# A change to a kernel

A Trainium2 kernel in raw Bass. Each change is traced through the code before it is run; then its result is given, and at the end why.

## The inputs

From the reference program:

~~~python
D_MODEL = 1024
BATCH = 1
SEQ = 512
DEPTH = 1
DEC_BATCH = 8
DEC_SEQ = 8
PAST_LEN = 4096
PAGE_SIZE = 128
D_INNER = 2 * D_MODEL
SSD_HEAD_DIM = 64
SSD_HEADS = D_INNER // SSD_HEAD_DIM
SSD_GROUPS = 4
HEADS_PER_GROUP = SSD_HEADS // SSD_GROUPS
D_STATE = 128
D_CONV = 4
CONV_DIM = D_INNER + 2 * SSD_GROUPS * D_STATE
SSD_CHUNK = 128
MLA_HEADS = 8
Q_LORA = D_MODEL // 4
KV_LORA = D_MODEL // 4
QK_NOPE = 128
ROPE_DIM = 64
V_HEAD = 128
ROPE_THETA = 10000.0
ATTN_SCALE = (QK_NOPE + ROPE_DIM) ** -0.5
Q_BLOCK = 128
N_EXPERTS = 32
TOP_K = 4
D_FF = D_MODEL
SWIGLU_ALPHA = 1.702
SWIGLU_LIMIT = 7.0
MOE_BLOCK = 128
DN_ALPHA = (2 * DEPTH) ** 0.25
DN_BETA = (8 * DEPTH) ** -0.25
LN_EPS = 1e-5
RMS_EPS = 1e-6
IN_SIZES = (Q_LORA, KV_LORA, ROPE_DIM, D_INNER, CONV_DIM, SSD_HEADS, D_MODEL, D_MODEL)
IN_SPLITS = tuple(int(s) for s in np.cumsum(IN_SIZES)[:-1])
D_IN_TOTAL = int(sum(IN_SIZES))
kernel_name = 'hybrid_ssd_mla_moe_deepnorm_step'
~~~

The reference program's inputs, by name, type and shape:

~~~text
x_prompt: float32 [1, 512, 1024]
x_sample: float32 [8, 8, 1024]
cache_kv_latent: float32 [1, 320, 128, 256]
cache_k_rope: float32 [1, 320, 128, 64]
state_ssm: float32 [1, 8, 32, 64, 128]
state_conv: float32 [1, 8, 3, 3072]
page_table: int32 [8, 32]
w_in: float32 [1, 1024, 7776]
ssd_conv_w: float32 [1, 4, 3072]
ssd_conv_b: float32 [1, 3072]
ssd_dt_bias: float32 [1, 32]
ssd_a_log: float32 [1, 32]
ssd_d: float32 [1, 32]
ssd_norm_g: float32 [1, 2048]
mla_q_norm_g: float32 [1, 256]
w_q_b: float32 [1, 256, 1536]
mla_kv_norm_g: float32 [1, 256]
w_kv_b: float32 [1, 256, 2048]
w_branch_a: float32 [1, 2048, 1024]
w_branch_b: float32 [1, 1024, 1024]
w_out: float32 [1, 1024, 1024]
ln1_g: float32 [1, 1024]
ln1_b: float32 [1, 1024]
router_w: float32 [1, 1024, 32]
router_b: float32 [1, 32]
exp_w_gu: float32 [1, 32, 1024, 2048]
exp_b_gu: float32 [1, 32, 2048]
exp_w_down: float32 [1, 32, 1024, 1024]
exp_b_down: float32 [1, 32, 1024]
ln2_g: float32 [1, 1024]
ln2_b: float32 [1, 1024]
~~~

## The kernel

This version passes the check below. Parts that the changes do not touch are left out, as marked.

~~~python
import math
from contextlib import ExitStack, contextmanager
import numpy as np
import concourse.bass as bass
from concourse import mybir
F32 = mybir.dt.float32
F32R = mybir.dt.float32r
I32 = mybir.dt.int32
U32 = mybir.dt.uint32
ALU = mybir.AluOpType
ACT = mybir.ActivationFunctionType
AX = mybir.AxisListType.X
P = 128
D = 1024
SEQ = 512
NSEQ, TS = 8, 8
NS = NSEQ * TS
T = SEQ + NS
NT = 5
ROWS = [P, P, P, P, NS]
KD = D // P
# ... lines 22 to 24 left out
HEADS, NOPE, ROPE, VH = 8, 128, 64, 128
QL = KVL = 256
QH = NOPE + ROPE
DI = 2048
G, HG, PD, NST = 4, 8, 64, 128
SH = G * HG
GW = HG * PD
# ... lines 32 to 49 left out
C_Q, C_KV, C_KR, C_Z = 0, QL, QL + KVL, QL + KVL + ROPE
C_X = C_Z + DI
C_DT = C_X + CONV
C_GA = C_DT + SH
# ... lines 54 to 123 left out
def signals(nc, stage):
    made = []
    def make(name):
        made.append(nc.alloc_semaphore(f"{stage}_{name}"))
        return made[-1]
    yield make
    nc.clear_and_free_semaphores(made)
    nc.all_engine_barrier()
def token_dram(prompt, sample, i):
    return prompt[P * i:P * (i + 1), :] if i < NT - 1 else sample
def stage_latents(nc, io, sb):
# ... lines 135 to 137 left out
    with ExitStack() as ctx:
        sem = ctx.enter_context(signals(nc, "latents"))
        buf = lambda n, s: ctx.enter_context(nc.sbuf_tensor(n, s, F32))
# ... lines 141 to 151 left out
        banks = ctx.enter_context(nc.psum_tensor("banks", [P, 8, 512], F32))
        page_in, paged, next_in = sem("page_in"), sem("paged"), sem("next_in")
        const_in, dt_in, g_in = sem("const_in"), sem("dt_in"), sem("g_in")
        w_in_ = [sem(f"w_in{c}") for c in range(CHUNKS)]
# ... lines 156 to 162 left out
        with nc.Block() as block:
            @block.sync
            def _(sp):
# ... lines 166 to 169 left out
                for c in range(CHUNKS):
                    ks = slice(PER_CHUNK * c, PER_CHUNK * (c + 1))
                    sp.dma_start(w_all[:, ks, 0:C_Z], w_view[:, ks, 0:C_Z]).then_inc(w_in_[c], 16)
                    if c == 0:
                        sp.dma_start(w_all[:, :, C_Z:N_ALL], w_view[:, :, C_DT:C_GA]).then_inc(dt_in, 16)
# ... lines 175 to 324 left out
def stage_prompt_attention(nc, io, sb):
    with ExitStack() as ctx:
        sem = ctx.enter_context(signals(nc, "prompt_attention"))
        buf = lambda n, s: ctx.enter_context(nc.sbuf_tensor(n, s, F32))
# ... lines 329 to 343 left out
        banks = ctx.enter_context(nc.psum_tensor("banks2", [P, 8, 512], F32))
# ... lines 345 to 355 left out
        with nc.Block() as block:
# ... lines 357 to 456 left out
            def _(act):
# ... lines 458 to 474 left out
                for a in range(2):
                    act.activation(kr_hi[a * ROPE:(a + 1) * ROPE], sb.krT[:, 0:SEQ], ACT.Copy).then_inc(kr_high, 1)
# ... lines 477 to 502 left out
            def _(dve):
# ... lines 504 to 533 left out
                for a in range(2):
                    dve.tensor_tensor(kr_lo[a * ROPE:(a + 1) * ROPE], sb.krT[:, 0:SEQ], kr_hi[0:ROPE].bitcast(F32), ALU.subtract).then_inc(kr_low, 1)
# ... lines 536 to 563 left out
def stage_sample_attention(nc, io, sb):
# ... lines 565 to 572 left out
    with ExitStack() as ctx:
        sem = ctx.enter_context(signals(nc, "sample_attention"))
        buf = lambda n, s: ctx.enter_context(nc.sbuf_tensor(n, s, F32))
# ... lines 576 to 605 left out
        banks = ctx.enter_context(nc.psum_tensor("banks3", [P, 8, 512], F32))
# ... lines 607 to 610 left out
        p_ready, p_out = [sem("p_ready0"), sem("p_ready1")], [sem("p_out0"), sem("p_out1")]
# ... lines 612 to 614 left out
        summed, merged, shifted, weighed, o_turned, ol_out, val_in = (sem(n) for n in (
# ... lines 616 to 618 left out
        with nc.Block() as block:
# ... lines 620 to 647 left out
            def _(pe):
# ... lines 649 to 655 left out
                def turn(n):
                    b, half = step(n)
                    pe.wait_ge(expd, n + 1)
                    for g in range(2):
                        if n >= 1:
                            pe.wait_ge(p_out[g], n)
# ... lines 662 to 685 left out
                def values(n):
# ... lines 687 to 689 left out
                    for k in range(BLK):
                        if k % 4 == 0:
                            pe.wait_ge(p_out[k // 4], n + 1)
# ... lines 693 to 713 left out
            def _(act):
                def copies(n):
# ... lines 716 to 718 left out
                    for g in range(2):
                        act.wait_ge(p_ready[g], n + 1)
                        act.activation(probT[:, n % 2, 4 * g:4 * g + 4, :], banks[:, 4 + g, :].rearrange("p (k n) -> p k n", k=4),
                                       ACT.Copy).then_inc(p_out[g], 1)
# ... lines 723 to 741 left out
                act.wait_ge(merged, 3)
                act.activation(share[:], share[:], ACT.Exp).then_inc(merged, 1)
                act.wait_ge(merged, 8)
# ... lines 745 to 752 left out
            def _(dve):
# ... lines 754 to 819 left out
                ins.then_inc(merged, 1)
                dve.wait_ge(merged, 1)
                dve.tensor_tensor(top[:, :, 0:1], stat[:, :, 0:1], other[:, :, 0:1], ALU.min).then_inc(merged, 1)
                dve.wait_ge(merged, 2)
                dve.tensor_tensor(share[:, :, 0:1], top[:, :, 0:1], stat[:, :, 0:1], ALU.subtract)
                dve.tensor_tensor(share[:, :, 1:2], top[:, :, 0:1], other[:, :, 0:1], ALU.subtract).then_inc(merged, 1)
                dve.wait_ge(merged, 4)
                dve.tensor_tensor(share2[:, :, 0:1], share[:, :, 0:1], stat[:, :, 1:2], ALU.mult)
                dve.tensor_tensor(share2[:, :, 1:2], share[:, :, 1:2], other[:, :, 1:2], ALU.mult).then_inc(merged, 1)
                dve.wait_ge(merged, 5)
                dve.tensor_tensor(top[:, :, 1:2], share2[:, :, 0:1], share2[:, :, 1:2], ALU.add).then_inc(merged, 1)
                dve.wait_ge(merged, 6)
                dve.reciprocal(top[:, :, 1:2], top[:, :, 1:2]).then_inc(merged, 1)
                dve.wait_ge(merged, 7)
                dve.tensor_tensor(share2[:, :, 0:1], share[:, :, 0:1], top[:, :, 1:2], ALU.mult).then_inc(merged, 1)
                dve.wait_ge(merged, 8)
# ... lines 836 to 845 left out
def stage_merge(nc, io, sb, gate_col, w, x_of, nk, tag):
    with ExitStack() as ctx:
        sem = ctx.enter_context(signals(nc, "merge" + tag))
        buf = lambda n, s, d=F32: ctx.enter_context(nc.sbuf_tensor(n + tag, s, d))
        ns = nk
        w_raw = buf("w_raw", [P, KD + ns, P])
        w_hi, w_lo = buf("w_mhi", [P, 2, KD + ns, P], F32R), buf("w_mlo", [P, 2, KD + ns, P], F32R)
        x_hi, x_lo = buf("x_mhi", [P, KD, T], F32R), buf("x_mlo", [P, KD, T], F32R)
        y_hi, y_lo = buf("y_mhi", [P, nk, T], F32R), buf("y_mlo", [P, nk, T], F32R)
        sig = buf("sig", [P, 2, T])
        banks = ctx.enter_context(nc.psum_tensor("banks" + tag, [P, 8, 512], F32))
        w_in_, y_w_in, gate_low = sem("w_in"), sem("y_w_in"), sem("gate_low")
        gate_high = sem("gate_high")
        w_high, w_low, t_high, t_low = sem("w_high"), sem("w_low"), sem("t_high"), sem("t_low")
        o_ready, o_out = sem("o_ready"), sem("o_out")
        gate_ready, y_ready, sig_out, prod_out = sem("gate_ready"), sem("y_ready"), sem("sig_out"), sem("prod_out")
# ... lines 862 to 865 left out
        with nc.Block() as block:
            @block.sync
            def _(sp):
                for m in range(n_m):
                    if m >= 1:
                        sp.wait_ge(w_low, m)
                    sp.dma_start(w_raw[:, 0:KD, :], gate_view[:, :, gate_col + m * P:gate_col + (m + 1) * P]).then_inc(w_in_, 16)
                    sp.dma_start(w_raw[:, KD:KD + ns, :], w_view[:, :, m * P:(m + 1) * P]).then_inc(y_w_in, 16)
            @block.tensor
            def _(pe):
# ... lines 876 to 893 left out
                for m in range(n_m):
# ... lines 895 to 897 left out
                    else:
                        pe.wait_ge(w_low, m + 1)
                    if m >= 2:
                        pe.wait_ge(sig_out, m - 1)
                        pe.wait_ge(prod_out, m - 1)
                    products(m, 0, KD, x_hi, x_lo, b).then_inc(gate_ready, 1)
                    if m == 0:
                        pe.wait_ge(w_low, 1)
                    products(m, KD, nk, y_hi, y_lo, b + 2).then_inc(y_ready, 1)
            @block.scalar
            def _(act):
                def high(m):
# ... lines 910 to 913 left out
                    act.activation(w_hi[:, m % 2], w_raw[:], ACT.Copy).then_inc(w_high, 1)
# ... lines 915 to 917 left out
                act.activation(w_hi[:, 0, 0:KD], w_raw[:, 0:KD], ACT.Copy).then_inc(gate_high, 1)
                act.wait_ge(y_w_in, 16)
                act.activation(w_hi[:, 0, KD:KD + ns], w_raw[:, KD:KD + ns], ACT.Copy).then_inc(w_high, 1)
# ... lines 921 to 924 left out
                for m in range(n_m):
# ... lines 926 to 929 left out
                    if m >= 2:
                        act.wait_ge(prod_out, m - 1)
                    act.activation(sig[:, m % 2, :].rearrange("p (a n) -> p a n", a=2), banks[:, b:b + 2, 0:H2], ACT.Sigmoid).then_inc(sig_out, 1)
            @block.vector
            def _(dve):
                def low(m):
                    dve.wait_ge(w_high, m + 1)
                    dve.tensor_tensor(w_lo[:, m % 2], w_raw[:], w_hi[:, m % 2].bitcast(F32), ALU.subtract).then_inc(w_low, 1)
# ... lines 938 to 941 left out
                for j in range(KD):
                    tile_low(j)
                    dve.wait_ge(o_ready, j + 1)
                    dve.tensor_copy(sb.oT[:, j, SEQ:T], banks[:, 4 + j % 4, 0:NS]).then_inc(o_out, 1)
                dve.wait_ge(gate_high, 1)
                dve.tensor_tensor(w_lo[:, 0, 0:KD], w_raw[:, 0:KD], w_hi[:, 0, 0:KD].bitcast(F32), ALU.subtract).then_inc(gate_low, 1)
                dve.wait_ge(w_high, 1)
                dve.tensor_tensor(w_lo[:, 0, KD:KD + ns], w_raw[:, KD:KD + ns], w_hi[:, 0, KD:KD + ns].bitcast(F32), ALU.subtract).then_inc(w_low, 1)
# ... lines 950 to 952 left out
                for m in range(n_m):
                    b = 4 * (m % 2)
                    if 1 <= m < n_m - 1:
                        low(m + 1)
                    dve.wait_ge(y_ready, m + 1)
# ... lines 958 to 993 stand in the diff
                    p, m = divmod(u, NM)
                    pe.wait_ge(w_low, u + 1)
                    if 4 <= u < NM + 4:
                        pe.wait_ge(sig_out, u - 3)
                    elif u >= NM + 4:
                        pe.wait_ge(prod_out, u - NM - 3)
                    for k in range(KD):
# ... lines 1001 to 1003 left out
                        for wp, parts in ((w_hi, (hi_of(t), lo_of(t))), (w_lo, (hi_of(t),))):
                            for n, part in enumerate(parts):
                                for piece in range(2):
                                    mm = pe.matmul(bank_of(u)[:, piece], wp[:, u % NW, k, :], part[:, piece * H2:(piece + 1) * H2],
                                                   start=(k == 0 and wp is w_hi and n == 0), stop=(k == KD - 1 and wp is w_lo))
                    mm.then_inc(w_used, 1)
            @block.scalar
            def _(act):
                def high(u):
                    act.wait_ge(raw_in[u % NR], 16 * (u // NR + 1))
                    if u >= NW:
                        act.wait_ge(w_used, u - NW + 1)
                    act.activation(w_hi[:, u % NW], w_raw[:, u % NR], ACT.Copy).then_inc(w_high, 1)
                def tile_high(t):
                    if t == 2 * KD:
                        act.wait_ge(w_used, NM)
# ... lines 1020 to 1026 stand in the diff
                    if u % NM < 4 and u < 2 * NM:
                        for j in range(2):
                            tile_high(KD * (u // NM + 1) + 2 * (u % NM) + j)
                    if u + NW < NU:
                        high(u + NW)
                    if u < NM:
                        act.wait_ge(w_used, u + 1)
                        act.activation(in_two(sig[:, u, :]), bank_of(u), ACT.Sigmoid).then_inc(sig_out, 1)
            @block.vector
            def _(dve):
                def low(u):
                    dve.wait_ge(w_high, u + 1)
# ... lines 1039 to 1048 stand in the diff
                    if u % NM < 4 and u < 2 * NM:
                        for j in range(2):
                            tile_low(KD * (u // NM + 1) + 2 * (u % NM) + j)
                    if u + NW < NU:
                        low(u + NW)
                    if u >= NM:
                        v, m = u - NM, u % NM
                        dve.wait_ge(w_used, u + 1)
                        dve.wait_ge(sig_out, m + 1)
                        if v >= 1:
                            dve.wait_ge(merged, v)
                        dve.tensor_tensor(in_two(prod[:]), bank_of(u), in_two(sig[:, m, :]), ALU.mult).then_inc(prod_out, 1)
                        dve.wait_ge(prod_out, v + 1)
                        dve.tensor_tensor(sb.mergedT[:, m, :], sb.mergedT[:, m, :], prod[:], ALU.add).then_inc(merged, 1)
def stage_conv(nc, io, sb):
    NR = NSEQ * (KC - 1) + KC + 1
    NO = (KC - 1) * (1 + NSEQ)
    LP = SEQ + KC - 1
    LS = TS + KC - 1
    with ExitStack() as ctx:
        sem = ctx.enter_context(signals(nc, "conv"))
        buf = lambda n, s: ctx.enter_context(nc.sbuf_tensor(n, s, F32))
        CW = 256
        NC = CONV // CW
        w = buf("w_x", [P, KD, CW])
        w_hi, w_lo = (ctx.enter_context(nc.sbuf_tensor(n, [P, 2, KD, CW], F32R)) for n in ("wx_hi", "wx_lo"))
        x_hi, x_lo = (ctx.enter_context(nc.sbuf_tensor(n, [P, KD, T], F32R)) for n in ("xc_hi", "xc_lo"))
        small = buf("small", [NR, CONV])
        smallT = buf("smallT", [P, NCT, NR])
        pre = buf("pre", [P, 3, LP + NSEQ * LS])
        acc = buf("acc", [P, 2, T])
        lastT = buf("lastT", [P, NCT, NO])
        last = small[0:NO, :]
        banks = ctx.enter_context(nc.psum_tensor("banks5", [P, 8, 512], F32))
        small_in, w_in_, first_in = sem("small_in"), sem("w_x_in"), [sem("first_in0"), sem("first_in1")]
        first_high, first_low = sem("first_high"), sem("first_low")
        x_high, x_low, w_high, w_low = sem("x_high"), sem("x_low"), sem("w_high"), sem("w_low")
# ... lines 1086 to 1090 left out
        w_view = io.w_in.rearrange("(k p) n -> p k n", p=P)
        sample = lambda slot: pre[:, slot, LP:].rearrange("p (b t) -> p b t", b=NSEQ)
        with nc.Block() as block:
            @block.sync
            def _(sp):
# ... lines 1096 to 1099 left out
                sp.dma_start(small[B0:NR, :], io.conv_b).then_inc(small_in, 16)
                for c in range(1, NC):
                    sp.wait_ge(w_low, c)
# ... lines 1103 to 1111 left out
            def _(pe):
# ... lines 1113 to 1116 left out
                for m in range(NCT):
                    c, b, at = m // 2, 2 * (m % 3), (m % 2) * P
                    if m >= 1:
                        pe.wait_ge(w_low, c + 1)
# ... lines 1121 to 1140 left out
            def _(act):
# ... lines 1142 to 1144 left out
                def high(c):
# ... lines 1146 to 1148 left out
                    act.activation(w_hi[:, c % 2], w[:], ACT.Copy).then_inc(w_high, 1)
                for k in range(KD):
                    act.activation(x_hi[:, k, :], sb.xT[:, k, :], ACT.Copy).then_inc(x_high, 1)
                for j in range(2):
                    act.wait_ge(first_in[j], 16)
                    act.activation(w_hi[:, 0, 4 * j:4 * j + 4], w[:, 4 * j:4 * j + 4], ACT.Copy).then_inc(first_high, 1)
# ... lines 1155 to 1172 left out
            def _(dve):
                def low(c):
                    dve.wait_ge(w_high, c + 1)
                    dve.tensor_tensor(w_lo[:, c % 2], w[:], w_hi[:, c % 2].bitcast(F32), ALU.subtract).then_inc(w_low, 1)
                for k in range(KD):
                    dve.wait_ge(x_high, k + 1)
                    dve.tensor_tensor(x_lo[:, k, :], sb.xT[:, k, :], x_hi[:, k, :].bitcast(F32), ALU.subtract).then_inc(x_low, 1)
                for j in range(2):
                    dve.wait_ge(first_high, j + 1)
                    dve.tensor_tensor(w_lo[:, 0, 4 * j:4 * j + 4], w[:, 4 * j:4 * j + 4], w_hi[:, 0, 4 * j:4 * j + 4].bitcast(F32), ALU.subtract).then_inc(first_low, 1)
                dve.wait_ge(first_low, 2)
                dve.sem_inc(w_low, 1)
# ... lines 1185 to 1187 left out
                dve.tensor_copy(smallT[:, PER:NCT, :], banks[:, 7, 0:(NCT - PER) * NR].rearrange("p (m r) -> p m r", m=NCT - PER)).then_inc(small_out, 1)
                dve.wait_ge(small_out, 1)
                dve.wait_ge(zeroed, 1)
                for m in range(NCT):
# ... lines 1192 to 1201 left out
                    ap, as_ = acc[:, m % 2, 0:SEQ], acc[:, m % 2, SEQ:T].rearrange("p (b t) -> p b t", b=NSEQ)
                    for k in range(KC):
                        wk = smallT[:, m, W0 + k:W0 + k + 1]
                        xp, xs = pre[:, s, k:k + SEQ], sample(s)[:, :, k:k + TS]
# ... lines 1206 to 1214 left out
                    dve.tensor_copy(lastT[:, m, 0:KC - 1], pre[:, s, SEQ:LP])
                    dve.tensor_copy(lastT[:, m, KC - 1:NO].rearrange("p (b k) -> p b k", b=NSEQ), sample(s)[:, :, TS:LS]).then_inc(kept, 1)
                for u in range(NCT // 4):
                    dve.wait_ge(last_ready, u + 1)
                    dve.tensor_copy(last[:, u * 512:(u + 1) * 512], banks[0:NO, u, :]).then_inc(last_out, 1)
def stage_ssd(nc, io, sb):
    with ExitStack() as ctx:
# ... lines 1222 to 1234 stand in the diff
        cb = buf("cb", [P, P])
        dec = buf("dec", [P, 3, HG, P])
        xdt, xend, xd = buf("xdt", [P, 2, GW]), buf("xend", [P, 2, GW]), buf("xd", [P, 2, GW])
        y = buf("y", [P, 2, GW])
        off = buf("off", [P, GW])
        zs = buf("zs", [P, GW])
        junk = zs
        ssq = buf("ssq6", [P, 2])
        stT = buf("stT", [NST, GW])
# ... lines 1244 to 1257 stand in the diff
        scaled, of_seq, z_ready, z_out, y_ready, y_step, gated, squared, rooted, inverse, normed = (sem(n) for n in (
            "x_scaled", "of_seq", "z_ready", "z_out", "y_ready", "y_step", "gated", "squared6", "rooted6", "inverse", "normed6"))
        yt_ready, yt_out, st_ready, st_step, st_new = (sem(n) for n in ("yt_ready", "yt_out", "st_ready", "st_step", "st_new"))
        hT_ready, hT_out, hT_out2, off_part, fin_ready, fin_out, hs_ready, hs_out = (sem(n) for n in (
            "hT_ready", "hT_out", "hT_out2", "off_part", "fin_ready", "fin_out", "hs_ready", "hs_out"))
# ... lines 1263 to 1267 left out
        z_view = io.w_in.rearrange("(k p) n -> p k n", p=P)
        tri = lambda i, n: K[0:n, K_TRI:K_TRI + n] if i < 4 else K[0:n, K_BTRI:K_BTRI + n]
        with nc.Block() as block:
            @block.sync
            def _(sp):
# ... lines 1273 to 1279 stand in the diff
                        sp.dma_start(h0[:, q], io.ssm[:, at:at + P, :].rearrange("b p n -> p b n")).then_inc(h_in, 16)
                def decays(k):
                    g, i = unit(k)
                    n = ROWS[i]
                    at = i * SH + g * HG
# ... lines 1285 to 1291 stand in the diff
                        sp.dma_start(io.o_ssms[:, at:at + P, :].rearrange("b p n -> p b n"), h0[:, q]).then_inc(h_out, 16)
                def norm_gains(g):
                    sp.dma_start(gn[:, g % 2], io.gn[:, g * GW:(g + 1) * GW].broadcast_to((P, GW))).then_inc(gn_in[g % 2], 16)
                z_weights(0)
                sp.wait_ge(rows_out, 1)
# ... lines 1297 to 1305 left out
                for k in range(N):
# ... lines 1307 to 1310 left out
                    if i == NT - 1:
                        new_states(g)
                        if g + 1 < G:
                            sp.wait_ge(h_out, 64 * (g + 1))
                            old_states(g + 1)
                    if i == 0 and 1 <= g < G - 1:
                        sp.wait_ge(z_ready, NT * g)
# ... lines 1318 to 1325 stand in the diff
                pool.wait_ge(vec_in, 48)
                for k in range(N):
                    g, i = unit(k)
                    n = ROWS[i]
                    pool.wait_ge(xs_out, k + 1)
# ... lines 1331 to 1337 left out
                    if i == NT - 1:
                        if g >= 1:
                            pool.wait_ge(st_ready, NT * g)
                        pool.tensor_tensor(c_of.rearrange("p (a b) x -> p a b x", a=2),
                                           sb.xbcT[:, 20 + g, SEQ:T].rearrange("p (a x) -> p a x", a=2).unsqueeze(2).broadcast_to((P, 2, 4, 32)),
# ... lines 1343 to 1345 left out
                        pool.tensor_tensor(b_of[:], b_t[0:NS, k % 2, :].unsqueeze(1).broadcast_to((NS, 4, NST)),
                                           K[0:NS, K_BMOD:K_BMOD + 4].unsqueeze(2).broadcast_to((NS, 4, NST)), ALU.mult).then_inc(of_seq, 1)
                        pool.wait_ge(e_out, g + 1)
                        for j in range(4):
                            pool.wait_ge(hT_ready, 4 * g + j + 1)
                            for b in (j, j + 4):
                                ins = pool.tensor_tensor(h0[:, :, b, :], h0[:, :, b, :], e_seq[:, :, b:b + 1].broadcast_to((P, 4, NST)), ALU.mult)
                            ins.then_inc(aged, 1)
            @block.tensor
            def _(pe):
# ... lines 1356 to 1391 left out
                def gate(k):
                    g, i = unit(k)
                    n = ROWS[i]
                    pe.wait_ge(wz_in[g % 2], 16 * (g // 2 + 1))
                    if k >= 1:
                        pe.wait_ge(z_out, k)
# ... lines 1398 to 1409 stand in the diff
                    n = ROWS[i]
                    at = slice(P * i, P * i + n)
                    pe.wait_ge(w_out, k + 1)
                    pe.wait_ge(scaled, k + 1)
                    if k >= 1:
# ... lines 1415 to 1417 left out
                    if i < NT - 1:
# ... lines 1419 to 1422 left out
                        pe.matmul(banks[0:NST, 6, :], b_t[0:n, k % 2, :], xend[0:n, k % 2, :], start=True, stop=True).then_inc(st_ready, 1)
# ... lines 1424 to 1428 left out
                    pe.wait_ge(h_in, 64 * (g + 1))
                    pe.wait_ge(of_seq, g + 1)
                    def turn_states(j):
                        if j == 0 and g >= 1:
                            pe.wait_ge(hs_out, 8 * g)
                        elif j == 1:
                            pe.wait_ge(fin_out, g + 1)
# ... lines 1436 to 1439 left out
                        for a, b in enumerate((j, j + 4)):
                            for q in range(4):
                                mm = pe.transpose(banks[:, (2, 6)[j % 2] + a, q * P:(q + 1) * P], h0[:, q, b, :], K[:, K_ID:K_ID + P])
# ... lines 1443 to 1494 left out
            def _(act):
# ... lines 1496 to 1509 left out
                for k in range(N + 2):
# ... lines 1511 to 1519 left out
                    if 1 <= k <= N:
# ... lines 1521 to 1523 left out
                        act.wait_ge(z_ready, j + 1)
                        if j >= 1:
                            act.wait_ge(gated, j)
                        if i == NT - 1:
                            for c in range(2):
                                ins = act.activation(zs[0:n, c * (GW // 2):(c + 1) * (GW // 2)], banks[64 * c:64 * (c + 1), 7, 0:GW // 2], ACT.Silu)
# ... lines 1530 to 1538 left out
                                       ACT.Copy).then_inc(yt_out, 1)
                    if 1 <= k <= N:
                        j = k - 1
                        g, i = unit(j)
                        n = ROWS[i]
                        if i == NT - 1:
# ... lines 1545 to 1551 stand in the diff
                                    act.wait_ge(off_part, 3 * g + m - 1)
                                elif g >= 1:
                                    act.wait_ge(y_ready, NT * g)
                                act.activation(h0T[:, 2 * (m % 2), :], banks[:, (2, 6)[m % 2], :], ACT.Copy).then_inc(hT_out, 1)
                        act.wait_ge(gated, j + 1)
# ... lines 1557 to 1562 left out
            def _(dve):
# ... lines 1564 to 1611 left out
                for k in range(N + 1):
# ... lines 1613 to 1637 left out
                    if k >= 1:
# ... lines 1639 to 1675 left out
                        dve.tensor_scalar(ssq[0:n, 1:2], ssq[0:n, 0:1], 1.0 / GW, RMS_EPS, ALU.mult, ALU.add).then_inc(mean_ready, 1)
# ... lines 1677 to 1687 left out
def expert_room(sb, w_more):
    room = sb.mergedT[:].rearrange("p k t -> p (k t)")
# ... lines 1690 to 1699 left out
def stage_choose(nc, io, sb):
    with ExitStack() as ctx:
        sem = ctx.enter_context(signals(nc, "choose"))
        buf = lambda n, s, d=F32: ctx.enter_context(nc.sbuf_tensor(n, s, d))
        K = sb.const
        h, w_raw, w_hi, w_lo = sb.h, sb.w_raw, sb.w_hi, sb.w_lo
        room = sb.xT[:].rearrange("p k t -> p (k t)")
# ... lines 1707 to 1720 left out
        flag, pos, over, before = buf("flag", [E, 4]), buf("pos", [E, 4]), buf("over", [E, 2]), buf("before", [E, 2])
# ... lines 1722 to 1729 left out
        banks = ctx.enter_context(nc.psum_tensor("banks7", [P, 8, 512], F32))
        w_in_, first_in = [sem(f"w_in{q}") for q in range(4)], [sem(f"first_in{s}") for s in range(AHEAD)]
# ... lines 1732 to 1745 left out
        with nc.Block() as block:
            @block.sync
            def _(sp):
                for q in range(4):
                    sp.dma_start(w_raw[q], io.wo[2 * P * q:2 * P * (q + 1), :].rearrange("(c p) n -> p c n", p=P)).then_inc(w_in_[q], 16)
                for i in range(NT):
                    sp.dma_start(h[0:ROWS[i], i, :], token_dram(io.xp, io.xs, i)).then_inc(x_in, 16)
                sp.dma_start(g_b, io.g1.broadcast_to((P, D))).then_inc(gb_in, 16)
                sp.dma_start(b_b, io.b1.broadcast_to((P, D))).then_inc(gb_in, 16)
                sp.dma_start(wr[:], io.wr.rearrange("(k p) n -> p k n", p=P)).then_inc(wr_in, 16)
                sp.dma_start(br[:], io.br.broadcast_to((P, E))).then_inc(wr_in, 16)
                for p0 in (0, E):
                    sp.dma_start(b_raw[p0:p0 + E, 0:2 * FF], io.bgu).then_inc(b_in, 16)
                    sp.dma_start(b_raw[p0:p0 + E, 2 * FF:3 * D], io.bdn).then_inc(b_in, 16)
# ... lines 1760 to 1763 left out
                for rows in (io.y_sum, io.h_rows):
                    sp.dma_start(rows[T:T + P].rearrange("r (q n) -> r q n", n=ZW),
                                 zero.unsqueeze(1).broadcast_to((P, D // ZW, ZW))).then_inc(cleared, 16)
                for s in range(AHEAD):
                    sp.wait_ge(wo_low, s + 1)
                    sp.dma_start(w_raw[s], weight_slot(io, 0, s)).then_inc(first_in[s], 16)
# ... lines 1770 to 1779 left out
            def _(pool):
# ... lines 1781 to 1783 left out
                pool.tensor_scalar(empty[:, :, 0], K[0:E, K_IOTA:K_IOTA + P], float(T), None, ALU.add).then_inc(zeroed, 1)
                pool.wait_ge(zeroed, 3)
                pool.wait_ge(wo_low, 4)
                pool.tensor_copy(sb.b_all[2 * E:P], K[2 * E:P, K_STRICT:K_STRICT + 1].broadcast_to((P - 2 * E, 3 * D))).then_inc(b_low, 1)
# ... lines 1788 to 1886 left out
            def _(act):
                def merged_high(i):
                    n = ROWS[i]
                    act.activation(part_of(i)[0][:, :, 0:n], sb.mergedT[:, :, P * i:P * i + n], ACT.Copy).then_inc(m_high, 1)
                def out_high(q):
                    act.wait_ge(w_in_[q], 16)
                    act.activation(w_hi[:, q], w_raw[q], ACT.Copy).then_inc(wo_high, 1)
                def expert_high(s):
                    act.wait_ge(first_in[s], 16)
                    act.activation(w_hi[:, s], w_raw[s], ACT.Copy).then_inc(exp_high, 1)
# ... lines 1897 to 1946 left out
            def _(dve):
# ... lines 1948 to 1952 left out
                def merged_low(i):
# ... lines 1954 to 1956 left out
                    dve.tensor_tensor(lo[:, :, 0:n], sb.mergedT[:, :, P * i:P * i + n], hi[:, :, 0:n].bitcast(F32), ALU.subtract).then_inc(m_low, 1)
                def out_low(q):
                    dve.wait_ge(wo_high, q + 1)
                    dve.tensor_tensor(w_lo[:, q], w_raw[q], w_hi[:, q].bitcast(F32), ALU.subtract).then_inc(wo_low, 1)
# ... lines 1961 to 2001 left out
                dve.tensor_tensor(w_lo[:, 0], w_raw[0], w_hi[:, 0].bitcast(F32), ALU.subtract).then_inc(exp_low, 1)
# ... lines 2003 to 2088 left out
def stage_experts_combine(nc, io, sb):
    NW = 12
# ... lines 2091 to 2093 left out
    with ExitStack() as ctx:
        sem = ctx.enter_context(signals(nc, "experts"))
        buf = lambda n, s, d=F32: ctx.enter_context(nc.sbuf_tensor(n, s, d))
        K = sb.const
        room = sb.xT[:].rearrange("p k t -> p (k t)")
        w_hi, w_lo = sb.w_hi, sb.w_lo
# ... lines 2100 to 2103 left out
        banks = ctx.enter_context(nc.psum_tensor("banks9", [P, 8, 512], F32))
        from_row, to_row, gate_row = buf("from_row", [P, 2, 1], I32), buf("to_row", [P, 2, 1], I32), buf("gate_row", [P, 2, 1])
        w_in_ = [sem(f"w_in{s}") for s in range(NW)]
# ... lines 2107 to 2131 left out
        def wait_low(eng, it, s):
            eng.wait_ge(lo_ready, it * NW + (NW + s + 1))
# ... lines 2134 to 2155 left out
        with nc.Block() as block:
            @block.sync
            def _(sp):
                def load(e, it, s, par):
                    if s < NRAW:
                        wait_low(sp, it - 1, s - NRAW + NW)
# ... lines 2162 to 2183 left out
                sp.dma_start(g_b, io.g2.broadcast_to((P, D))).then_inc(gain_in, 16)
                sp.dma_start(b_b, io.b2.broadcast_to((P, D))).then_inc(gain_in, 16)
# ... lines 2186 to 2246 left out
            def _(pe):
# ... lines 2248 to 2298 left out
                pe.sem_inc(w_used, NW)
# ... lines 2300 to 2317 left out
            def _(act):
                def high(it, s, par):
                    act.wait_ge(w_in_[s], it * 16 + 16)
                    act.wait_ge(w_used, it * NW + s + 1 + NW - NHI)
                    act.activation(w_hi[:, s % NHI], raw(s, par), ACT.Copy).then_inc(hi_ready, 1)
# ... lines 2323 to 2329 left out
                def run(it, par):
# ... lines 2331 to 2346 left out
                    act.wait_ge(w_used, it * NW + 2 * NW)
# ... lines 2348 to 2363 left out
            def _(dve):
                def low(it, s, par):
                    dve.wait_ge(hi_ready, it * NW + s + 1)
                    dve.tensor_tensor(w_lo[:, s % NHI], raw(s, par), w_hi[:, s % NHI].bitcast(F32), ALU.subtract).then_inc(lo_ready, 1)
# ... lines 2368 to 2400 left out
                dve.sem_inc(lo_ready, NW + 1)
# ... lines 2402 to 2437 left out
def program(nc, io):
    with ExitStack() as ctx:
        buf = lambda n, s: ctx.enter_context(nc.sbuf_tensor(n, s, F32))
        sb = Tensors()
        sb.const, sb.xT, sb.dt = buf("const", [P, K_W]), buf("xT", [P, KD, T]), buf("dt", [P, NT, SH])
        sb.mergedT = buf("mergedT", [P, KD, T])
        with ExitStack() as att:
            abuf = lambda n, s: att.enter_context(nc.sbuf_tensor(n, s, F32))
            sb.cT = abuf("cT", [P, 2, T])
            sb.krT = abuf("krT", [ROPE, T])
            sb.oT = abuf("oT", [P, HEADS, T])
# ... lines 2449 to 2451 left out
            sb.olS = sb.mergedT[:].rearrange("p k t -> p (k t)")[:, 0:2 * HEADS * NS].rearrange("p (r h n) -> p r h n", r=2, h=HEADS)
            sb.c_new = sb.mergedT[0:NS].rearrange("p k t -> p (k t)")[:, KD * T - KVL:KD * T]
            sb.page_rows = att.enter_context(nc.sbuf_tensor("page_rows", [P, NSEQ, 4], I32))
            with ExitStack() as hold:
                sb.rows_ahead = hold.enter_context(nc.sbuf_tensor("rows_ahead", [P, AHEAD_UNITS, BLK, KVL], F32))
                sb.rots_ahead = hold.enter_context(nc.sbuf_tensor("rots_ahead", [P, AHEAD_UNITS, BLK, ROPE], F32))
                with ExitStack() as own:
                    obuf = lambda n, s: own.enter_context(nc.sbuf_tensor(n, s, F32))
# ... lines 2460 to 2462 left out
                    sb.qnT = obuf("qnT", [P, 2, T])
                    sb.wq = obuf("wq", [P, 2, HEADS * QH])
                    stage_latents(nc, io, sb)
                    stage_prompt_attention(nc, io, sb)
                stage_sample_attention(nc, io, sb)
            stage_merge(nc, io, sb, C_GB, io.wb, lambda k: sb.oT[:, k, :], HEADS, "_b")
        with ExitStack() as scan:
# ... lines 2470 to 2477 stand in the diff
            sb.slot = mbuf("slot", [P, NT, TOPK], I32)
            sb.tok = mbuf("tok", [P, ITEMS + 2, 2])
            sb.item_expert = mbuf("item_expert", [1, ITEMS + 2], I32)
            sb.item_slot = mbuf("item_slot", [1, NOVF + 2], I32)
            sb.n_over = mbuf("n_over", [1, 1], I32)
            sb.pair = mbuf("pair", [P, NT * TOPK, 2])
            sb.w_more = mbuf("w_raw", [P, NRAW - 2, 2, FF])
            sb.w_raw = expert_room(sb, sb.w_more)
            sb.b_all = mbuf("b_all", [P, 3 * D], F32R)[:]
            sb.w_hi, sb.w_lo = mbuf("w_hi", [P, 4, 2, FF], F32R), mbuf("w_lo", [P, 4, 2, FF], F32R)
# ... lines 2488 to 2490 left out
_INS = {'x_prompt': None, 'x_sample': None, 'cache_kv_latent': None, 'cache_k_rope': None, 'state_ssm': None,
        'state_conv': None, 'page_table': None, 'w_in': None, 'ssd_conv_w': None, 'ssd_conv_b': None,
# ... lines 2493 to 2496 left out
_OUTS = [(1, SEQ, D), (NSEQ, TS, D), (1, 1, SEQ, KVL), (1, 1, SEQ, ROPE), (1, 1, SH, PD, NST), (1, 1, KC - 1, CONV),
         (1, NSEQ, TS, KVL), (1, NSEQ, TS, ROPE), (1, NSEQ, SH, PD, NST), (1, NSEQ, KC - 1, CONV)]
# ... lines 2499 to 2501 left out
    io = Tensors()
    io.xp = i['x_prompt'][0]
    io.xs = i['x_sample'].rearrange("b t d -> (b t) d")
    io.cache_c = i['cache_kv_latent'][0]
    io.cache_r = i['cache_k_rope'][0]
    io.ssm = i['state_ssm'][0].rearrange("b h p n -> b (h p) n")
    io.conv = i['state_conv'][0].rearrange("b k c -> (b k) c")
    io.pages = i['page_table']
    io.w_in = i['w_in'][0]
    io.conv_w = i['ssd_conv_w'][0]
    io.conv_b = i['ssd_conv_b']
    io.dt_bias = i['ssd_dt_bias']
    io.a_log = i['ssd_a_log']
    io.d_skip = i['ssd_d']
    io.gn = i['ssd_norm_g']
    io.gq = i['mla_q_norm_g']
    io.wq = i['w_q_b'][0]
    io.gkv = i['mla_kv_norm_g']
    io.wkv = i['w_kv_b'][0]
    io.wa = i['w_branch_a'][0]
    io.wb = i['w_branch_b'][0]
    io.wo = i['w_out'][0]
    io.g1 = i['ln1_g']
    io.b1 = i['ln1_b']
    io.wr = i['router_w'][0]
    io.br = i['router_b']
    io.wgu = i['exp_w_gu'][0]
    io.bgu = i['exp_b_gu'][0]
    io.wdn = i['exp_w_down'][0]
    io.bdn = i['exp_b_down'][0]
    io.g2 = i['ln2_g']
    io.b2 = i['ln2_b']
    io.consts = i['consts']
    io.rope = i['rope']
    io.o_yp = outs[0][0]
    io.o_ys = outs[1].rearrange("b t d -> (b t) d")
    io.o_cp = outs[2][0, 0]
    io.o_krp = outs[3][0, 0]
    io.o_ssmp = outs[4][0, 0].rearrange("h p n -> (h p) n")
    io.o_convp = outs[5][0, 0]
    io.o_cs = outs[6][0].rearrange("b t d -> (b t) d")
    io.o_krs = outs[7][0].rearrange("b t d -> (b t) d")
    io.o_ssms = outs[8][0].rearrange("b h p n -> b (h p) n")
    io.o_convs = outs[9][0].rearrange("b k c -> (b k) c")
    io.h_rows = scratch("h_rows", (T + P, D))
    io.slots = scratch("slots", (NEMPTY + P, 2))
    io.q_rows = scratch("q_rows", (NSEQ, 32, (KVL + ROPE) // 32, HEADS * TS))
    io.acs_rows = scratch("acs_rows", (NT * SH, P))
    io.y_sum = scratch("y_sum", (T + P, D))
# ... lines 2551 to 2565 left out
~~~

## The check

Each version is built for the chip and then run in the instruction-level simulator with its race detector on. The run must end, and the outputs must be finite and agree with the reference within bounds. A version can fail by a data race, a semaphore race, a deadlock, NaN or inf, wrong values, a read of memory that it has not written, or a refusal by the build. The simulator fills memory that was never written with NaN and refuses most reads of bytes that still belong to an earlier tile.

## Change 1, to the kernel above

~~~diff
--- before.py
+++ after.py
@@ -958,36 +958,37 @@
                     dve.wait_ge(sig_out, m + 1)
                     dve.tensor_tensor(sb.mergedT[:, m, :].rearrange("p (a n) -> p a n", a=2), banks[:, b + 2:b + 4, 0:H2],
                                       sig[:, m % 2, :].rearrange("p (a n) -> p a n", a=2), ALU.mult).then_inc(prod_out, 1)
-def stage_merge_a(nc, io, sb):
+def merge_view(io, u):
+    p, m = divmod(u, D // P)
+    view = [io.w_in[:, C_GA:C_GA + D], io.wa[0:D, :], io.wa[D:2 * D, :]][p]
+    return view.rearrange("(k p) n -> p k n", p=P)[:, :, m * P:(m + 1) * P]
+def stage_merge_a(nc, io, sb, sem):
     NR, NW = 2, 2
     NM = D // P
     with ExitStack() as ctx:
-        sem = ctx.enter_context(signals(nc, "merge_a"))
         buf = lambda n, s, d=F32: ctx.enter_context(nc.sbuf_tensor(n, s, d))
-        part_hi, part_lo = buf("part_hi_a", [P, 2, KD, T], F32R), buf("part_lo_a", [P, 2, KD, T], F32R)
-        w_raw = buf("w_raw_a", [P, NR, KD, P])
-        w_hi, w_lo = buf("w_mhi_a", [P, NW, KD, P], F32R), buf("w_mlo_a", [P, NW, KD, P], F32R)
+        w_raw, w_hi = buf("w_raw_a", [P, NR, KD, P]), buf("w_mhi_a", [P, NW, KD, P], F32R)
+        late_lo = buf("late_lo_a", [P, KD, T], F32R)
+        part_hi, part_lo = buf("part_hi_a", [P, 2, KD, T], F32R), buf("part_lo_a", [P, KD, T], F32R)
+        w_lo = buf("w_mlo_a", [P, NW, KD, P], F32R)
         prod = buf("prod_a", [P, T])
         sig = sb.xbcT[:, DI // P:NCT, :]
         banks = ctx.enter_context(nc.psum_tensor("banks_a", [P, 8, 512], F32))
-        raw_in = [sem(f"raw_in{r}") for r in range(NR)]
+        raw_in = sb.raw_in
         w_high, w_low, w_used = sem("w_high"), sem("w_low"), sem("w_used")
         t_high, t_low, sig_out, prod_out, merged = sem("t_high"), sem("t_low"), sem("sig_out"), sem("prod_out"), sem("merged")
         NU = 3 * NM
-        views = [io.w_in[:, C_GA:C_GA + D], io.wa[0:D, :], io.wa[D:2 * D, :]]
         source = lambda t: sb.xT[:, t, :] if t < KD else sb.yT[:, t - KD, :]
         hi_of = lambda t: part_hi[:, t // KD % 2, t % KD, :]
-        lo_of = lambda t: part_lo[:, t // KD % 2, t % KD, :]
+        lo_of = lambda t: (late_lo if t // KD % 2 else part_lo)[:, t % KD, :]
         bank_of = lambda u: banks[:, 2 * (u % 4):2 * (u % 4) + 2, 0:H2]
         in_two = lambda t: t.rearrange("p (a n) -> p a n", a=2)
         with nc.Block() as block:
             @block.sync
             def _(sp):
-                for u in range(NU):
-                    p, m = divmod(u, NM)
-                    if u >= NR:
-                        sp.wait_ge(w_low, u - NR + 1)
-                    sp.dma_start(w_raw[:, u % NR], views[p].rearrange("(k p) n -> p k n", p=P)[:, :, m * P:(m + 1) * P]).then_inc(raw_in[u % NR], 16)
+                for u in range(NR, NU):
+                    sp.wait_ge(w_low, u - NR + 1)
+                    sp.dma_start(w_raw[:, u % NR], merge_view(io, u)).then_inc(raw_in[u % NR], 16)
             @block.tensor
             def _(pe):
                 for u in range(NU):
@@ -1020,7 +1021,7 @@
                     act.activation(hi_of(t), source(t), ACT.Copy).then_inc(t_high, 1)
                 for t in range(KD):
                     tile_high(t)
-                    if t == 4:
+                    if t == 0:
                         high(0)
                 high(1)
                 for u in range(NU):
@@ -1039,10 +1040,13 @@
                     dve.tensor_tensor(w_lo[:, u % NW], w_raw[:, u % NR], w_hi[:, u % NW].bitcast(F32), ALU.subtract).then_inc(w_low, 1)
                 def tile_low(t):
                     dve.wait_ge(t_high, t + 1)
+                    if t == KD:
+                        dve.wait_ge(sb.p_out, 16 * G)
+                        dve.wait_ge(sb.h_out, 64 * G)
                     dve.tensor_tensor(lo_of(t), source(t), hi_of(t).bitcast(F32), ALU.subtract).then_inc(t_low, 1)
                 for t in range(KD):
                     tile_low(t)
-                    if t == 4:
+                    if t == 0:
                         low(0)
                 low(1)
                 for u in range(NU):
@@ -1222,13 +1226,16 @@
         sem = ctx.enter_context(signals(nc, "ssd"))
         buf = lambda n, s: ctx.enter_context(nc.sbuf_tensor(n, s, F32))
         K = sb.const
+        wz0 = buf("wz0", [P, KD, GW])
+        states = buf("states", [P, 4 * (NSEQ + 1) * NST])
+        wz = (wz0, buf("wz1", [P, KD, GW]))
+        m_raw = wz0[:].rearrange("p k n -> p (k n)")[:, 0:2 * KD * P].rearrange("p (r k n) -> p r k n", r=2, k=KD)
         dt_b, a_b, d_b = buf("dt_b", [P, SH]), buf("a_b", [P, SH]), buf("d_b", [P, SH])
         gn = buf("gn", [P, 2, GW])
         t1, t23 = buf("t1", [P, NT, SH]), buf("t23", [P, 2 * NT * SH])
         t2, t3 = (t23[:, NT * SH * j:NT * SH * (j + 1)].rearrange("p (i h) -> p i h", i=NT) for j in range(2))
         dta, acs, aend, e_acs, w_end, e_end = (buf(n, [P, NT, SH]) for n in ("dta", "acs", "aend", "e_acs", "w_end", "e_end"))
-        wz = buf("wz", [P, 2, KD, GW])
-        h0 = buf("h0", [P, 4, NSEQ, NST])
+        h0 = states[:, 0:4 * NSEQ * NST].rearrange("p (q b n) -> p q b n", q=4, b=NSEQ)
         h0T = buf("h0T", [NST, 4, GW])
         xs_t = buf("xs_t", [P, 2, GW])
         b_t = buf("b_t", [P, 2, NST])
@@ -1244,14 +1251,14 @@
         c_of = t23[:, 0:NSEQ * 32].rearrange("p (b x) -> p b x", b=NSEQ)
         b_of = buf("b_of", [NS, 4, NST])
         e_seq = t1[:, 0, 0:4 * NSEQ].rearrange("p (q b) -> p q b", q=4)
-        st_out = buf("st_out", [P, 4, NST])
+        st_out = states[:, 4 * NSEQ * NST:4 * (NSEQ + 1) * NST].rearrange("p (q n) -> p q n", q=4)
         acsT = st_out[:, 0:2, :]
         banks = ctx.enter_context(nc.psum_tensor("banks6", [P, 8, 512], F32))
         N = G * NT
         NEW_BANK = (2, 5, 5, 2)
         unit = lambda k: divmod(k, NT)
         vec_in, wz_in = sem("vec_in"), [sem("wz_in0"), sem("wz_in1")]
-        h_in, h_out, p_out = sem("h_in"), sem("h_stored"), sem("p_stored")
+        h_in, h_out, p_out = sem("h_in"), sb.h_out, sb.p_out
         prep_v, prep_a, sums_ready, sums_out = sem("prep_v"), sem("prep_a"), sem("sums_ready"), sem("sums_out")
         xs_ready, xs_out, cb_ready, cb_out, seg_out, dec_out, w_out = (sem(n) for n in (
             "xs_ready", "xs_out", "cb_ready", "cb_out", "seg_out", "dec_out", "w_out"))
@@ -1273,7 +1280,7 @@
                 for t, src in ((dt_b, io.dt_bias), (a_b, io.a_log), (d_b, io.d_skip)):
                     sp.dma_start(t[:], src.broadcast_to((P, SH))).then_inc(vec_in, 16)
                 def z_weights(g):
-                    sp.dma_start(wz[:, g % 2], z_view[:, :, C_Z + g * GW:C_Z + (g + 1) * GW]).then_inc(wz_in[g % 2], 16)
+                    sp.dma_start(wz[g % 2][:], z_view[:, :, C_Z + g * GW:C_Z + (g + 1) * GW]).then_inc(wz_in[g % 2], 16)
                 def old_states(g):
                     for q in range(4):
                         at = g * GW + q * P
@@ -1285,7 +1292,7 @@
                     sp.dma_start(dec[0:n, k % 3, :, 0:n], io.acs_rows[at:at + HG, 0:n].unsqueeze(0).broadcast_to((n, HG, n))).then_inc(dec_in[k % 3], 16)
                 def new_states(g):
                     sp.wait_ge(fin_out, g + 1)
-                    sp.dma_start(io.o_ssmp[g * GW:(g + 1) * GW, :].rearrange("(q p) n -> p q n", p=P), st_out[:]).then_inc(p_out, 16)
+                    sp.dma_start(io.o_ssmp[g * GW:(g + 1) * GW, :].rearrange("(q p) n -> p q n", p=P), st_out).then_inc(p_out, 16)
                     sp.wait_ge(hs_out, 8 * (g + 1))
                     for q in range(4):
                         at = g * GW + q * P
@@ -1318,8 +1325,10 @@
                         z_weights(g + 1)
                         sp.wait_ge(normed, NT * g)
                         norm_gains(g + 1)
-                sp.wait_ge(p_out, 16 * G)
-                sp.wait_ge(h_out, 64 * G)
+                    if i == 0 and g == G - 1:
+                        sp.wait_ge(z_ready, NT * g)
+                        for u in range(2):
+                            sp.dma_start(m_raw[:, u], merge_view(io, u)).then_inc(sb.raw_in[u], 16)
             @block.gpsimd
             def _(pool):
                 pool.wait_ge(prep_v, 9)
@@ -1398,12 +1407,12 @@
                     if i == NT - 1:
                         for q in range(KD):
                             for c in range(2):
-                                mm = pe.matmul(banks[64 * c:64 * (c + 1), 7, 0:GW // 2], sb.xT[:, q, SEQ:T], wz[:, g % 2, q, c * (GW // 2):(c + 1) * (GW // 2)],
+                                mm = pe.matmul(banks[64 * c:64 * (c + 1), 7, 0:GW // 2], sb.xT[:, q, SEQ:T], wz[g % 2][:, q, c * (GW // 2):(c + 1) * (GW // 2)],
                                                start=(q == 0), stop=(q == KD - 1))
                         mm.then_inc(z_ready, 1)
                         return
                     for q in range(KD):
-                        mm = pe.matmul(banks[0:n, 7, :], sb.xT[:, q, P * i:P * i + n], wz[:, g % 2, q, :], start=(q == 0), stop=(q == KD - 1))
+                        mm = pe.matmul(banks[0:n, 7, :], sb.xT[:, q, P * i:P * i + n], wz[g % 2][:, q, :], start=(q == 0), stop=(q == KD - 1))
                     mm.then_inc(z_ready, 1)
                 def outputs(k):
                     g, i = unit(k)
@@ -1545,7 +1554,7 @@
                             act.wait_ge(fin_ready, g + 1)
                             if g >= 1:
                                 act.wait_ge(p_out, 16 * g)
-                            act.activation(st_out[:].rearrange("p q n -> p (q n)"), banks[:, 6, :], ACT.Copy).then_inc(fin_out, 1)
+                            act.activation(st_out.rearrange("p q n -> p (q n)"), banks[:, 6, :], ACT.Copy).then_inc(fin_out, 1)
                             for m in range(4):
                                 act.wait_ge(hT_ready, 4 * g + m + 1)
                                 if m >= 2:
@@ -2470,8 +2479,11 @@
             sb.xbcT = scan.enter_context(nc.sbuf_tensor("xbcT", [P, NCT, T], F32))
             sb.yT = sb.xbcT[:, 0:DI // P, :]
             stage_conv(nc, io, sb)
+            sem = scan.enter_context(signals(nc, "scan"))
+            sb.h_out, sb.p_out = sem("h_stored"), sem("p_stored")
+            sb.raw_in = [sem(f"raw_in{r}") for r in range(2)]
             stage_ssd(nc, io, sb)
-            stage_merge_a(nc, io, sb)
+            stage_merge_a(nc, io, sb, sem)
         with ExitStack() as moe:
             mbuf = lambda n, s, d=F32: moe.enter_context(nc.sbuf_tensor(n, s, d))
             sb.h = mbuf("h", [P, NT, D])
~~~

### Trace

1. Inventory, in diff order.
 - `merge_view(io, u)` is new: `divmod(u, 8)` picks one of three weight views and a 128-column slice.
 - `stage_merge_a` takes `sem` from outside. Its buffers become `w_raw`, `w_hi`, `late_lo`, `part_hi`, a one-slot `part_lo`, `w_lo`. `raw_in` comes from `sb`, and `lo_of` chooses between `late_lo` and `part_lo`.
 - The merge sync loop starts at `u = NR = 2`.
 - `high(0)` and `low(0)` move from after tile 4 to after tile 0. `tile_low(8)` gains waits on `sb.p_out` and `sb.h_out`.
 - `stage_ssd`: `wz` splits into `wz0`/`wz1`, `m_raw` views `wz0`, and `h0` and `st_out` become views of `states`. `h_out` and `p_out` come from `sb`.
 - The ssd sync queue drops its final `p_out` and `h_out` waits, and loads two merge weight blocks at `i == 0, g == 3`.
 - `program` allocates the shared semaphores under stage "scan".

2. Layout after `xbcT`, in bytes per partition. In ssd, `wz0` is 8*512*4 = 16384, at 0 to 16384. `states` is 4*9*128*4 = 18432, at 16384 to 34816. `wz1` follows, to 51200. In merge, `w_raw` is 2*8*128*4 = 8192, at 0 to 8192; `w_hi` is 8192 more, to 16384; `late_lo` is 8*576*4 = 18432, at 16384 to 34816. With consecutive stack allocation from one base, `late_lo` covers exactly `states`, and `m_raw` (the first 2048 floats of `wz0`) covers exactly `w_raw`. These buffers are the first `buf` calls in both stages, and `sem` takes no SBUF. All sizes are multiples of 32 bytes, so modest alignment adds no gap. Totals are unchanged: two `wz` slots become two tensors, `h0` plus `st_out` become `states`, and a two-slot `part_lo` becomes two tensors.

3. Are the new views well formed? `h0` takes floats 0 to 4096 as (4, 8, 128), and `st_out` takes 4096 to 4608 as (4, 128). They are disjoint. `acsT = st_out[:, 0:2, :]` remains a slice of the same region. `h0[:, q]`, `h0[:, :, b, :]` and `st_out.rearrange("p q n -> p (q n)")` all fit. Partitions stay in dim 0. `m_raw[:, u]` is (P, 8, 128), matching `merge_view`'s (p k n). For u = 0 and 1, p = 0 and m = u, so both come from the gate view; u = 23 gives p = 2, m = 7, the last slice of `io.wa[D:2*D]`. The old indexing gave the same.

4. Does the early load overwrite `wz0` while the gate still reads it? Groups 0 and 2 use `wz0`; groups 1 and 3 use `wz1`. At k = 15 the queue executes `sp.wait_ge(z_ready, NT * g)`, that is 15. `gate(k)` adds one per unit on its last matmul, and matmuls complete in program order, so 15 means units 0 to 14, all of group 2, have been read. Group 3 reads `wz1`. The earlier fill of `wz0` was waited on by the gate through `wz_in`. No write to `wz0` follows: `z_weights(g + 1)` last runs at g = 2 and fills `wz[1]`. The overwrite is ordered.

5. Can that wait stall the queue? In group 1 the same queue waits for 5 at k = 5, and in group 2 for 10 at k = 10. The new wait of 15 at k = 15 has the same offset, and needs `gate(14)`, whose inputs are `wz0` for group 2 (issued at k = 5) and `z_out` 14. Neither asks for anything the sync queue issues after k = 15. The added DMAs wait on nothing else, and `decays` in the left-out lines keeps its distance from k. No cycle appears.

6. Who writes the first two `w_raw` slots? The ssd queue does, with `raw_in[0]` and `raw_in[1]` rising to 16. In merge, `high(0)` waits `raw_in[0] >= 16`, and `high(1)` waits `raw_in[1] >= 16`. The load for u = 2 waits `w_low >= 1`, posted by `low(0)` after both readers of slot 0, and brings `raw_in[0]` to 32. `high(2)` asks for 16*(1+1) = 32. At u = 23 the load waits `w_low >= 22` and `high(23)` asks 16*12 = 192 on `raw_in[1]`; one prefetched and eleven later loads give 192. The Trainium skill ("DMA: Bandwidth & Descriptors") warns that two DMAs in flight on one semaphore can fill each other's count. Here u+2 is issued only after u was consumed, so no such pair exists.

7. Does clearing lose the prefetch count? The ssd `signals` exit clears only its own `made`. `h_out`, `p_out` and `raw_in` belong to the outer "scan" list, entered before `stage_ssd` and cleared after `stage_merge_a`. All `raw_in` increments are consumed by `high`. The names in "scan" (`h_stored`, `p_stored`, `raw_in0/1`, `w_high` and the rest) do not repeat.

8. The removed waits leave group 3's stores in flight past the stage. They read `h0` and `st_out`, bytes 16384 to 34816. Which merge write reaches those first? `lo_of(t)` gives `part_lo` for t = 0 to 7, `late_lo` for 8 to 15, and `part_lo` for 16 to 23. The first `late_lo` write is `tile_low(8)`, which waits `p_out >= 64` and `h_out >= 256`. Totals: 4 stores of 16 give 64; 4 groups of 4 stores of 16 give 256. Both are the full counts, so all the data has been read. DVE writes every `late_lo` tile in order after that. `w_raw`, `w_hi`, `part_hi`, `part_lo`, `w_lo` and `prod` lie outside the range.

9. The same two waits also order the outstanding increments before the "scan" clear. Nothing else in ssd asks for group 3's count: the activation wait reaches `16 * 3` and the sync wait 192.

10. Reuse of `part_lo` for t = 16: `tile_high(16)` waits `w_used >= 8`, so units 0 to 7, the readers of tiles 0 to 7, are complete; `tile_low(16)` waits `t_high >= 17`. `late_lo` is written once per tile and never reused.

11. Moving `high(0)`/`low(0)`: ACT runs tile 0, weight 0, tile 1; DVE runs tile 0, weight 0 after `w_high >= 1`, then tile 1 after `t_high >= 2`. No cross wait arises. The matmul may now pass `w_low >= 1` with only tile 0's low part done, so per-k tile waits matter. Their lines (1001 to 1003) are left out and unchanged; the old placement after tile 4 could not cover k = 5 to 7 for unit 0 either, so a tile wait must already stand there.

12. Weighing: no printed access is unordered, and counts meet their totals. The riskiest access is the first write of `late_lo` over stores still draining from `states`, closed by `dve.wait_ge(sb.h_out, 64 * G)` and its `p_out` neighbour. Next is the prefetch into `w_raw`'s bytes under the name `wz0`, closed by `z_ready >= 15`, `raw_in`, and the equal offsets of step 2. What remains open is the allocator's placement. A pass is forecast.

Verdict before the run: it passes the check (chance of passing: 85 in 100).

### Result

The version read memory that it had not written, or went out of bounds.

~~~text
RuntimeError: Attempt to read data for sbuf tensor w_raw_a (id: 124) accessed memory that's potentially conflicting with
  - wz0 (line 1227, 
~~~

## Trying a fix

The message, cut after "line 1227,", refuses a read of w_raw_a (id 124) because its bytes conflict with wz0. In stage_ssd the added load fills m_raw, a view of wz0, with units 0 and 1. stage_merge_a allocates w_raw_a separately over those bytes and loads only from u = 2, so high(0) reads bytes never written as w_raw_a. raw_in orders the transfer but does not change the bytes' owner. The line that sets it off is the separate allocation of w_raw_a. A repair must keep one tensor live through both stages. Hoisting wz0 into scan does this and keeps the prefetch. late_lo must then come directly after wz0, still over states; w_hi there would overwrite stores in flight. late_lo itself is written before it is read.

~~~diff
--- before.py
+++ after.py
@@ -968,6 +968,7 @@
     with ExitStack() as ctx:
         buf = lambda n, s, d=F32: ctx.enter_context(nc.sbuf_tensor(n, s, d))
-        w_raw, w_hi = buf("w_raw_a", [P, NR, KD, P]), buf("w_mhi_a", [P, NW, KD, P], F32R)
+        w_raw = sb.m_raw
         late_lo = buf("late_lo_a", [P, KD, T], F32R)
+        w_hi = buf("w_mhi_a", [P, NW, KD, P], F32R)
         part_hi, part_lo = buf("part_hi_a", [P, 2, KD, T], F32R), buf("part_lo_a", [P, KD, T], F32R)
         w_lo = buf("w_mlo_a", [P, NW, KD, P], F32R)
@@ -1227,8 +1228,8 @@
         buf = lambda n, s: ctx.enter_context(nc.sbuf_tensor(n, s, F32))
         K = sb.const
-        wz0 = buf("wz0", [P, KD, GW])
+        wz0 = sb.wz0
         states = buf("states", [P, 4 * (NSEQ + 1) * NST])
         wz = (wz0, buf("wz1", [P, KD, GW]))
-        m_raw = wz0[:].rearrange("p k n -> p (k n)")[:, 0:2 * KD * P].rearrange("p (r k n) -> p r k n", r=2, k=KD)
+        m_raw = sb.m_raw = wz0[:].rearrange("p k n -> p (k n)")[:, 0:2 * KD * P].rearrange("p (r k n) -> p r k n", r=2, k=KD)
         dt_b, a_b, d_b = buf("dt_b", [P, SH]), buf("a_b", [P, SH]), buf("d_b", [P, SH])
         gn = buf("gn", [P, 2, GW])
@@ -2483,4 +2484,5 @@
             sb.h_out, sb.p_out = sem("h_stored"), sem("p_stored")
             sb.raw_in = [sem(f"raw_in{r}") for r in range(2)]
+            sb.wz0 = scan.enter_context(nc.sbuf_tensor("wz0", [P, KD, GW], F32))
             stage_ssd(nc, io, sb)
             stage_merge_a(nc, io, sb, sem)
~~~

The prefetch and high now use one live tensor. late_lo still takes bytes 16384 to 34816, exactly states, behind both store waits; w_hi moves over wz1, whose readers have finished. Keeping all of wz0 raises the merge to 108800 bytes, below the roughly 112 KB of stage_ssd from the same base, so space suffices. Counts are unchanged. The remaining risk is a second fault in the merge, which the refused read hid. Chance of passing: 88 in 100.

The patched version passed the check.

The pass confirms that the prefetch may be read through one live `wz0`; it tests no hunk alone and, not being run on a chip, shows nothing there. It cures the fault and keeps the prefetch, but leaves the second half of `wz0` idle in the merge. If the two first buffers had one base, the load, the wait and the bytes of the prefetch are what they were; the reader's address now follows from the tensor itself and not from matching placement. "A repair must keep one tensor live through both stages" is too wide, since the version before the change loaded units 0 and 1 in the merge and needed no such tensor. The separate allocation of `w_raw_a` stood in that version too; it became a fault when `range(NR, NU)` left units 0 and 1 to the load into `m_raw`. "`late_lo` must then come directly after `wz0`" holds only while the store waits stand at `t == KD`. That placement over `states` still rests on allocation order.

## Why change 1 failed

The check's text decides: most reads are refused while the bytes still belong to an earlier tile. Before the change, the merge stage loaded all 24 blocks into its own tensor.

On a chip the failing version would likely be unharmed (not run), if both first buffers start at one base. `high` waits for the full 16 on `raw_in`, which the Trainium skill's DMA page says means the data has landed.

The trace in hindsight. Step 6 asked the right question, "Who writes the first two `w_raw` slots?", and answered "The ssd queue does", then checked only semaphore counts and the order of the loads. Step 2 had already noted that "`m_raw` ... covers exactly `w_raw`", and equal addresses were taken as enough. The owner of the bytes was not tested, although the printed code allocates the two tensors in separate stage scopes.

Step 12 repeats the error where it calls the prefetch "closed by `z_ready >= 15`, `raw_in`, and the equal offsets of step 2". Those order the bytes but do not hand them to a new tensor. It left "the allocator's placement" open, yet matching placement was not enough to pass.

The recounts in steps 4, 6 and 8 hold: 15 for the overwrite, 192 on `raw_in[1]`, 64 and 256 for the stores. The patched version leaves those waits as they were.

To carry over. When a prefetch crosses from one stage to the next, check that the reader uses the same live tensor that the load wrote. Under this check, a fresh allocation over the same bytes does not inherit them, even with matching addresses and a correct semaphore wait.
